# A change to a kernel

A Trainium2 kernel in raw Bass. Each change is traced through the code before it is run; then its result is given, and at the end why.

## The inputs

From the reference program:

~~~python
D_MODEL = 1024
BATCH = 1
SEQ = 512
DEPTH = 2
CTX_LEN = 256
GRID_W = 64
MIX_WIDTH = D_MODEL
GLA_HEADS = 4
GLA_DV = MIX_WIDTH // 2 // GLA_HEADS
GLA_DK = GLA_DV // 2
GLA_RANK = 16
GLA_TAU = 16.0
GLA_CHUNK = 64
GLA_K_W = GLA_HEADS * GLA_DK
GLA_V_W = GLA_HEADS * GLA_DV
FOURIER_GROUPS = 4
FOURIER_WIDTH = MIX_WIDTH // 4
CONV_GROUPS = 4
CONV_WIDTH = MIX_WIDTH - GLA_V_W - FOURIER_WIDTH
CONV_K = 3
FFN_HIDDEN = -(-8 * D_MODEL // (3 * 256)) * 256
RMS_EPS = 1e-6
N_MOD = 6
STATE_COLS = GLA_K_W + GLA_V_W + 2 * GLA_RANK
IN_COLS = STATE_COLS + GLA_K_W + GLA_V_W + FOURIER_WIDTH + 3 * CONV_WIDTH
STATE_SPLITS = [GLA_K_W, GLA_K_W + GLA_V_W, GLA_K_W + GLA_V_W + GLA_RANK]
kernel_name = "hybrid_gla_fourier_conv_dit_block"
_drawn_inputs = setup_inputs
def setup_inputs(seed: int = 0) -> dict:
    key = jax.random.key(seed)
    ks = jax.random.split(key, 24)
    f32 = jnp.float32
    D = D_MODEL
    def nrm(k, shape, scale):
        return jax.random.normal(k, shape, f32) * scale
    def gain(k, shape):
        return 1.0 + 0.05 * jax.random.normal(k, shape, f32)
    return {
        "x": nrm(ks[0], (BATCH, SEQ, D), 1.0),
        "c": nrm(ks[1], (BATCH, D), 1.0),
        "ctx": nrm(ks[2], (BATCH, CTX_LEN, D), 1.0),
        "c_ctx": nrm(ks[3], (D,), 1.0),
        "w_mod": nrm(ks[4], (DEPTH, D, N_MOD * D), 0.5 * D ** -0.5),
        "b_mod": nrm(ks[5], (DEPTH, N_MOD * D), 0.02),
        "g_mix_pre": gain(ks[6], (DEPTH, D)),
        "g_mix_post": gain(ks[7], (DEPTH, D)),
        "g_ffn_pre": gain(ks[8], (DEPTH, D)),
        "g_ffn_post": gain(ks[9], (DEPTH, D)),
        "w_in": nrm(ks[10], (DEPTH, D, IN_COLS), D ** -0.5),
        "w_dec_f": nrm(ks[11], (DEPTH, GLA_RANK, GLA_K_W), GLA_RANK ** -0.5),
        "b_dec_f": nrm(ks[12], (DEPTH, GLA_K_W), 0.1),
        "w_dec_b": nrm(ks[13], (DEPTH, GLA_RANK, GLA_K_W), GLA_RANK ** -0.5),
        "b_dec_b": nrm(ks[14], (DEPTH, GLA_K_W), 0.1),
        "gla_norm_w": gain(ks[15], (DEPTH, GLA_V_W)),
        "conv_w": nrm(ks[16], (DEPTH, CONV_K, CONV_WIDTH), CONV_K ** -0.5),
        "conv_b": nrm(ks[17], (DEPTH, CONV_WIDTH), 0.02),
        "w_out": nrm(ks[18], (DEPTH, MIX_WIDTH, D), MIX_WIDTH ** -0.5),
        "w_ffn_in": nrm(ks[19], (DEPTH, D, 2 * FFN_HIDDEN), D ** -0.5),
        "w_ffn_out": nrm(ks[20], (DEPTH, FFN_HIDDEN, D), FFN_HIDDEN ** -0.5),
    }
def setup_inputs(seed=0):
    import zlib
    import numpy as np
    out = dict(_drawn_inputs(seed))
    spreads = {}
    factors = {'ctx': 2.79,
     'c_ctx': 4.06,
     'g_mix_post': 3.214,
     'g_ffn_post': 3.18,
     'b_dec_f': 4.914,
     'b_dec_b': 4.862,
     'gla_norm_w': 5.357,
     'conv_b': 8.0}
    for name, (base, spread) in spreads.items():
        noise = np.random.default_rng([zlib.crc32(name.encode()), seed]).standard_normal(out[name].shape)
        drawn = base * np.exp(spread * noise) if base else spread * noise
        out[name] = __import__('jax').numpy.asarray(drawn.astype(out[name].dtype))
    for name, factor in factors.items():
        out[name] = (out[name] * factor).astype(out[name].dtype)
    return out
~~~

## The kernel

This version passes the check below. Parts that the changes do not touch are left out, as marked.

~~~python
import itertools
from contextlib import ExitStack
import numpy as np
import concourse.bass as bass
from concourse import mybir
from concourse.alu_op_type import AluOpType as ALU
F32 = mybir.dt.float32
F32R = mybir.dt.float32r
I32 = mybir.dt.int32
ACT = mybir.ActivationFunctionType
P = 128
DEPTH, D, SEQ, CTX = 2, 1024, 512, 256
TOK = SEQ + CTX
KT = D // P
# ... lines 15 to 17 left out
BLOCKS = (8, 8, 6)
# ... lines 19 to 24 left out
C_F = C_R + VW
C_B, C_C, C_U = C_F + FW, C_F + 2 * FW, C_F + 3 * FW
W_IN = ([("lr", 0, C_LR)] + [("k", j, j * P) for j in range(2)] + [("v", j, KW + j * P) for j in range(4)]
        + [("r", j, C_R + j * P) for j in range(4)] + [("q", j, C_Q + j * P) for j in range(2)]
        + [("f", j, C_F + j * P) for j in range(2)] + [("c", j, C_C + j * P) for j in range(2)]
        + [("u", j, C_U + j * P) for j in range(2)] + [("b", j, C_B + j * P) for j in range(2)])
STATE_NAMES = ("lr", "k", "v")
RAW, RING = 2, 4
STEPS = [(0, 4), (1, 5), (0, 5), (1, 4), (0, 0), (1, 3), (0, 1), (1, 2), (0, 2), (1, 1), (0, 3), (1, 0)]
GROUPS, MW = 3, 2048
DOTS = {0: dict([(x, 3) for x in range(4, 6)] + [(x, 2) for x in range(6, 19)]),
        1: dict([(x, 2) for x in range(4, 13)] + [(x, 1) for x in range(13, 19)])}
FFN_DOTS = {("ffn_in", 0): 3, ("ffn_out", 0): 3, ("ffn_in", 1): 2}
SLOTS = 3
PB, PG, PCW, PCB, PGN, PCOLS = 0, 48, 80, 86, 88, 92
FAST = 4
HALF = TOK // 2
LOW_P, LOW_S = (0, 1, 2, 5, 6), (3, 4)
WHOLE = {0: (1, 1), 1: (1, 2), 6: (2, 2)}
READ_ACT, READ_DVE = (0, 3), (1, 2, 4, 5, 6)
def fast_pairs(b):
    first = sum(BLOCKS[:b])
    return range(max(first, FAST), first + BLOCKS[b])
def normal_pairs(L, b):
    first = sum(BLOCKS[:b])
    return range(first, min(first + BLOCKS[b], FAST) if L == 0 else first + BLOCKS[b])
def tiles_of(L):
    return (4, 5, 0, 1, 2, 3) if L == 0 else (0, 1, 2, 3)
def build_order():
    modk = lambda L, g, ks: order.extend(("modk", L, g, k) for k in ks)
# ... lines 55 to 65 stand in the diff
        more = nxt[0] < DEPTH
        late = lambda m: order.append(("late", L, w, m))
        piece = lambda *ks: modk(1, w, () if w else ks)
        def steps(kind, s, ks):
            if kind == "res":
                order.extend(("res", L, w, s, k) for k in ks)
            elif more:
                order.extend((kind,) + nxt + (s, k) for k in ks)
        def head(j, s, a, b):
            order.append(("head", L, w, j, s, a, b))
        def take(m):
            order.append(("take", L, w, m))
        def ahead(m):
            if (L, w) == (0, 0) or m < RING:
                order.append(("ahead", L, w, m))
        if L == 0:
            late(0)
            order.append(("mean", L, w, 0))
            late(1)
            ahead(0)
            take(0)
            steps("res", 0, (0, 1))
            take(1)
            for i in range(3):
                late(2 + i)
                if not w or i == 0:
                    ahead(1 + i)
                steps("sq", 0, ((0,), (1, 2), (3, 4))[i])
                piece(2 + i)
                steps("res", 0, (2 * i + 2, 2 * i + 3))
# ... lines 96 to 108 left out
            steps("nrm", 0, range(2))
            if not w:
                take(5)
            steps("nrm", 0, (2,))
# ... lines 113 to 116 left out
            steps("nrm", 0, (3, 4))
            take(7)
            ahead(6)
            head(0, 0, 0, 5)
            steps("nrm", 0, (5, 6))
            order.append(("mean", L, w, 1))
            steps("nrm", 0, (7,))
            ahead(7)
            head(0, 0, 5, KT)
            steps("res", 1, range(KT))
            head(1, 0, 0, 5)
# ... lines 128 to 131 left out
            head(1, 0, 5, own)
            steps("sq", 1, range(4, KT))
            head(1, 0, own, KT)
# ... lines 135 to 138 left out
            steps("nrm", 1, range(KT))
            piece(7)
            order.append(("head", L, w, 0, 1))
            if not w:
                order.append(("mturn", 1, w))
            order.append(("head", L, w, 1, 1))
        else:
# ... lines 146 to 164 left out
            if more:
                order.append(("rstd",) + nxt + (0,))
                late(6)
                steps("nrm", 0, range(2))
                take(5)
                steps("nrm", 0, (2,))
                late(7)
                take(6)
                steps("nrm", 0, (3, 4))
                take(7)
                head(0, 0, 0, 5)
                steps("nrm", 0, (5, 6))
                order.append(("mean", L, w, 1))
                steps("nrm", 0, (7,))
                head(0, 0, 5, KT)
                order.append(("head", L, w, 1, 0))
                steps("res", 1, range(KT))
                head(2, 0, 0, 5)
                steps("sq", 1, range(4))
                head(2, 0, 5, KT)
                steps("sq", 1, range(4, KT))
                order.append(("rstd",) + nxt + (1,))
                order.append(("head", L, w, 3, 0))
                steps("nrm", 1, range(KT))
                order.extend(("head", L, w, j, 1) for j in range(4))
# ... lines 190 to 198 left out
    for L in range(DEPTH):
# ... lines 200 to 228 left out
        for a, tt in enumerate(tiles):
            order.append(("score", L, tt))
            if a == 0:
                order.append(("halves", L))
# ... lines 233 to 245 left out
        first = 0
# ... lines 247 to 251 left out
        for b, nb in enumerate(BLOCKS):
            if normal_pairs(L, b):
                order.append(("ffn_in", L, b, first))
# ... lines 255 to 261 left out
            first += nb
# ... lines 263 to 265 left out
def chunks_of(e):
    kind, L = e[0], e[1]
# ... lines 268 to 280 left out
    if kind == "ffn_out":
        first = sum(BLOCKS[:e[2]])
        return [("fout", L, m, first, BLOCKS[e[2]]) for m in range(KT)]
# ... lines 284 to 290 left out
def parts(e):
    both = e[1] == 0 or (e[0] in ("sq", "rstd", "nrm") and e[2] == 0)
# ... lines 293 to 299 left out
class Plan:
    def __init__(self):
        self.n0, self.full, self.before, self.acc = {}, {}, {}, {}
        n, used, kinds, copies, acc = 0, dict.fromkeys(("A0", "A1", "N0", "N1", "G0", "G1"), 0), {}, {}, 0
        g = 0
        for e in ORDER:
# ... lines 306 to 311 left out
            elif kind == "modh" and e[3] == 0:
# ... lines 313 to 319 left out
            elif kind in ("z", "turn", "four"):
# ... lines 321 to 324 left out
                else:
                    units = [f"G{g % 2}"]
# ... lines 327 to 331 left out
            elif kind == "gate":
                units = [f"G{e[3]}"]
# ... lines 334 to 371 left out
PLAN = Plan()
PIECES = [e for e in ORDER if e[0] == "modk"]
PIECE = {e: i for i, e in enumerate(PIECES)}
MTURN = {e: i + 1 for i, e in enumerate(x for x in ORDER if x[0] in ("mturnh", "mturn"))}
COEF = {e: i + 1 for i, e in enumerate(x for x in ORDER if x[0] in ("mturnh", "mturn", "mcoef"))}
# ... lines 377 to 379 left out
LOW_V = (0, 3, 5, 7)
TAKEN = {e: i + 1 for i, e in enumerate(x for x in ORDER if x[:3] == ("take", 1, 1) and x[3] < KT - 1)}
SQ, NRM, RES = ({e: i + 1 for i, e in enumerate(x for x in ORDER if x[0] == kind)} for kind in ("sq", "nrm", "res"))
# ... lines 383 to 386 left out
LOWS = {e: i + 1 for own in (True, False)
        for i, e in enumerate(x for x in ORDER if x[0] == "nrm" and (x[4] in LOW_V) == own)}
# ... lines 389 to 401 left out
KEPT = {n + RING + j: (L, j) for (L, _), n in TWICE.items() for j in range(4)}
FIRST_FFN = PLAN.n0[("ffn_in", 0, 0, 0)]
def replaced(n):
    return n - 2 * RING if n - RING in KEPT else n - RING
def piece_before(p):
    if p < 2:
        return PLAN.n0[("proj", 0, 19)] + RAW + RING - 1
    if PIECES[p][1:] == (1, 0, 7):
        return PLAN.n0[("late", 0, 0, 0)] + 11
    return PLAN.n0[PIECES[p - 2]] + RAW + RING - 1
def tile_before(t):
    L = TILES[t][1]
    if t - (L0_TILES if L else 0) < SLOTS:
        return PLAN.n0[("proj", 1, 0)] + RING if L else PLAN.n0[("proj", 0, 1)] + RAW + RING - 1
    return PLAN.n0[TILES[t - SLOTS]] + RAW + RING
def bass_hybrid_block(nc: bass.Bass, stream, pairs, modh, modw, modv, vecs, xT, pos_row, pos_col, cols, wdec, masks, mats, wide, x_keep, out):
    with ExitStack() as ctx:
# ... lines 419 to 422 left out
        first = ExitStack()
        with first:
            raw0 = sb("raw0", [P, KT, 1024], stack=first)
        h_hi = sb("h_hi", [P, KT, TOK], F32R)
        h_lo = sb("h_lo", [P, KT, TOK], F32R)
        raw = sb("raw", [P, RAW, 1024])
        ring_high, ring_low, pieces_t = ExitStack(), ExitStack(), ExitStack()
        with ring_high:
            w_hi = sb("w_hi", [P, RING, 1024], F32R, stack=ring_high)
        w_place = sb("w_place", [P, RING, 1024])
        with ring_low:
            w_lo = sb("w_lo", [P, RING, 1024], F32R, stack=ring_low)
        w_sum = sb("w_sum", [P, RING, 1024])
# ... lines 436 to 498 left out
            S = sb("S", [P, 2, 12, 2, DV], stack=mix)
# ... lines 500 to 520 left out
        G = [ps("G0", 512), ps("G1", 512)]
# ... lines 522 to 525 left out
        raw_in = [sem(f"raw_in{j}") for j in range(RAW)]
# ... lines 527 to 545 left out
        haff_ready, hhi_ready = sem("haff_ready"), sem("hhi_ready")
        yn_ready, rstd_copied, half_done = sem("yn_ready"), sem("rstd_copied"), sem("half_done")
        hlo_ready_p, hlo_ready_v = sem("hlo_ready_p"), sem("hlo_ready_v")
# ... lines 549 to 553 left out
        coef_step, mrow_ready, mod_turned = sem("coef_step"), sem("mrow_ready"), sem("mod_turned")
# ... lines 555 to 562 left out
        def chunk_at(n):
# ... lines 564 to 569 left out
            return w_hi[:, n % RING, 0:WIDTH[n]], w_lo[:, n % RING, 0:WIDTH[n]]
# ... lines 571 to 580 left out
        def lo_wait(eng, n):
            eng.wait_ge(lo_done, n + 1)
        def read_out(eng, e):
            for u, before in PLAN.before[e]:
                eng.wait_ge(free[u], before + 1)
        def proj(L, name, j):
            return ("proj", L, [w[:2] for w in W_IN].index((name, j)))
        def h_wait(eng, L, w, s, k):
            e = ("nrm", L, w, s, k)
            eng.wait_ge(hlo_ready_v if k in LOW_V else hlo_ready_p, LOWS[e])
        def unit_of(e):
            u = PLAN.before[e][0][0]
            return G[int(u[1])][:, :] if u[0] == "G" else N[:, 512 * int(u[1]):512 * int(u[1]) + 512]
        def sum_bank(e):
            at = PLAN.before[e if e[0] == "mean" else ("sq",) + e[1:4] + (0,)][0][0]
            t0, t1, _ = span(e)
            return {"N0": N[:, 0:t1 - t0], "N1": N[:, 512:512 + t1 - t0], "G0": G[0][:, 0:t1 - t0],
                    "G1": G[1][:, 0:t1 - t0]}[at]
        def rstd_at(e):
            t0, t1, _ = span(e)
            return sum_bank(e) if e in IN_PSUM else rstd[:, t0:t1]
        def sq_at(e):
            s, k = e[3:]
            at = 256 * (1 + k // 2 % 2)
            return sqs[k % 2][:, at:at + CTX] if s else sqs[k % 2][:, 0:span(e)[1]]
        def scaled(e, j):
            t0, t1, _ = span(e)
            return ((N, G[1]) if e[3] else A)[j % 2][:, 0:t1 - t0]
        def square_at(m):
            return N[:, 512:768] if m % 2 else G[0][:, 0:256]
        affine = {k: (N[:, 0:SEQ], A[1][:, 0:SEQ])[i % 2] for i, k in enumerate(LOW_V)}
        def affine_at(e):
            t0, t1, _ = span(e)
            return affine[e[4]][:, 0:t1 - t0] if ("rstd",) + e[1:4] in IN_PSUM and e[4] in LOW_V else y[:, e[4], t0:t1]
        def tile_at(t):
            if t % SLOTS < 2:
                return mraw[:, 0, 1024 * (t % SLOTS):1024 * (t % SLOTS) + 1024]
            return bg[:, :, :].rearrange("p a b -> p (a b)")[:, 0:1024] if t < L0_TILES else mraw[:, 1, 1024:2048]
        def vec_at(v):
            return mraw[:, 1, 1024 * v:1024 * v + 1024]
        def piece_at(p):
            return mraw[:, p % 2, :]
        def half_at(h, k):
            if h == 0:
                return raw0[:, k, :]
            return mraw[:, k // 2, 1024 * (k % 2):1024 * (k % 2) + 1024] if k < 4 else (w_place, w_sum)[k // 2 - 2][:, 2 + k % 2, :]
        def half_bank(h):
            return N[:, 512:768] if h else G[0][:, 0:256]
        def piece_in(p):
            return mod_in[p % 2], 16 * (p // 2 + 1)
        def o_at(b, h):
            pr, hp = divmod(h, 2)
            return A[b][:, hp * 512 + pr * P:hp * 512 + (pr + 1) * P]
        def o_all(b, mean):
            return A[b][:, :].rearrange("p (q m r) -> p q m r", q=2, m=2)[:, :, mean, :]
        def halves_of(L, ch):
            for t0, n, at in ((0, SEQ, 0), (SEQ, CTX, HALF_SEQ))[:1 if L else 2]:
                yield fy[:, ch, t0:t0 + n // 2 + 1], A[ch][:, at:at + n // 2 + 1]
                yield fy[:, ch, t0 + n - 1:t0 + n // 2:-1], A[ch][:, 512 + at + 1:512 + at + n // 2]
        def chunk_kind(n):
            return CHUNKS[n][0]
        def y_all(h, tt):
            return h[:, 0:4, tt * P:(tt + 1) * P].rearrange("p (r q) t -> p q r t", q=2)
        def quarter(t):
            return t.rearrange("p (k t) -> p k t", k=4)
        ring_f = lambda q, pos: f_weight(w_sum, q, pos)
# ... lines 647 to 660 left out
        def ring_half(q, pos):
            b = block_of(q)
            h = (2 * (n_out(b) % RING) + pos) % (2 * RING)
# ... lines 664 to 673 left out
        BANKS = [N[:, 0:HALF], N[:, 512:512 + HALF], G[0][:, 0:HALF], G[1][:, 0:HALF],
# ... lines 675 to 677 left out
            return next(b for b in range(len(BLOCKS)) if q + FAST in fast_pairs(b))
        def in_block(q, pos):
            return 7 * (q + FAST - fast_pairs(block_of(q))[0]) + pos
        def bank(q, pos):
            return BANKS[in_block(q, pos) % 8]
        def readers(b, units):
            last = fast_pairs(b)[-1] - FAST
            uses = [(q, pos) for q in (last - 1, last) for pos in range(7)][-8:]
            uses = [u for u in uses if BANK_UNIT[in_block(*u) % 8] in units]
            return max([got(*u) for u in uses if u[1] in READ_ACT], default=0), max([summed(*u) for u in uses if u[1] in READ_DVE], default=0)
        def got(q, pos):
            return 2 * q + READ_ACT.index(pos) + 1
        def summed(q, pos):
            return 5 * q + READ_DVE.index(pos) + 1
        part, up = mrow[:, 0:HALF], ssq[:, 0:TOK]
        lo_half, hi_half = slice(0, HALF), slice(HALF, TOK)
        block = ctx.enter_context(nc.Block())
        @block.sync
        def _(sp):
            sp.dma_start(par[:, :], cols).then_inc(par_in, 16)
            sp.dma_start(one_d[:, :], wide[:, 256:384]).then_inc(one_in, 16)
            def piece(p):
                sp.wait_ge(tile_used, L0_TILES)
                if p >= 2:
                    sp.wait_ge(mod_used, p - 1)
                sp.dma_start(piece_at(p), modw[p]).then_inc(piece_in(p)[0], 16)
            sp.dma_start(posr[:, :, :], pos_row).then_inc(x_in, 16)
            sp.dma_start(posc[:, :, :], pos_col).then_inc(x_in, 16)
            sp.dma_start(x[:, :, 0:SEQ], xT[:, :, 0:SEQ]).then_inc(x_in, 16)
            def chunk(n):
# ... lines 708 to 719 stand in the diff
                sp.wait_ge(sums_ready, 4 * (q + 1))
            def pair(q):
                if q > 1:
                    pair_read(q - 2)
                if q % 2 == 0:
                    for j in range(2):
                        sp.dma_start(raw[:, j, :], pairs[q, :, j, :]).then_inc(pair_in[0], 16)
                else:
                    if q == 1:
                        sp.wait_ge(mod_used, PIECE[("modk", 1, 0, KT - 1)] + 1)
                    sp.dma_start(m_flat[:, 2 * H4:2 * H4 + 1024], pairs[q, :, 0, :]).then_inc(pair_in[1], 16)
                    for j in (1, 2):
                        sp.dma_start(A_raw(q, 2, j), pairs[q, :, 1, 512 * (j - 1):512 * j]).then_inc(pair_in[1], 16)
            def tile(t):
                if t in (0, L0_TILES):
                    if t:
                        sp.wait_ge(chunk_used, TWICE[0, 1] + KT)
                    if t:
                        sp.wait_ge(mod_used, PIECE[("modk", 1, 0, KT - 1)] + 1)
                    else:
                        sp.wait_ge(half_used, 2 * KT)
                    nv = 1 if t else 2
                    sp.dma_start(mraw[:, 1, 0:1024 * nv], vecs[:, 0:1024 * nv].to_broadcast([P, 1024 * nv])).then_inc(vec_in, 16)
                if t >= SLOTS:
                    sp.wait_ge(tile_used, t - SLOTS + 1)
                sp.dma_start(tile_at(t), modv[t]).then_inc(tile_in[t % SLOTS], 16)
            p, t = 0, 0
            for n in range(N_CHUNKS):
                while t < len(TILES) and tile_before(t) <= n:
                    tile(t)
# ... lines 750 to 761 left out
                if n == FIRST_FFN + RING + 1:
# ... lines 763 to 765 left out
                if n == RAW:
# ... lines 767 to 770 left out
                if n >= RAW:
                    sp.wait_ge(lo_done, n - RAW + 1)
                    chunk(n)
                if n == RING - 1:
# ... lines 775 to 778 left out
        def _(pool):
            done = [0]
            pool.wait_ge(coef_step, 1)
            def low(n, i=None):
# ... lines 783 to 785 left out
                pool.tensor_tensor(lo, like_chunk(n, raw[:, n % RAW, 0:WIDTH[n]]), hi.bitcast(F32),
# ... lines 787 to 791 left out
                    rounds = (same - n) // 4
                    if rounds > 1:
                        with pool.Fori(0, rounds, 1) as i:
                            for j in range(4):
                                low(n + j, i)
                        n += 4 * rounds
                    for m in range(n, same):
                        low(m)
                    done[0] = same
            for e in ORDER:
                if e[0] == "res" and e in YN:
                    low_until(N_CHUNKS)
                    k, (t0, t1, _) = e[4], span(e)
                    pool.wait_ge(rstd_copied, 1)
                    pool.tensor_tensor(y[:, k, t0:t1], y[:, k, t0:t1], rstd[:, t0:t1], ALU.mult).then_inc(yn_ready, 1)
                if e[0] == "fold":
                    low_until(PLAN.n0[("wout", e[1])])
                    T = tokens(e[1])
                    for ch in range(2):
                        pool.wait_ge(four_hi, 2 * e[1] + ch + 1)
                        pool.tensor_tensor(h_lo[:, 4 + ch, 0:T], fy[:, ch, 0:T], h_hi[:, 4 + ch, 0:T].bitcast(F32),
                                           ALU.subtract).then_inc(four_lo, 1)
                if e[0] == "fast":
                    low_until(n_out(e[2]))
                    for pair in fast_pairs(e[2]):
                        q = pair - FAST
                        for pos in LOW_P:
                            lo = f_weight(w_lo, q, pos)
                            src = A_raw(q, *WHOLE[pos]) if pos in WHOLE else ring_f(q, pos)
                            pool.wait_ge(f_hi, 7 * q + pos + 1)
# ... lines 822 to 829 stand in the diff
                    pool.tensor_tensor(h_lo[:, k, t0:t1], y[:, k, t0:t1], h_hi[:, k, t0:t1].bitcast(F32),
                                       ALU.subtract).then_inc(hlo_ready_p, 1)
            low_until(N_CHUNKS)
        @block.tensor
        def _(pe):
            def unit_free(e):
                for u, before in PLAN.before[e]:
                    if before:
                        pe.wait_ge(free[u], before)
            def split_matmul(dst, n, ranges, k, src, first, last):
                (wh, wl), (hi, lo) = k_tile(n, k), src
                for a, b, p in ((wh, hi, 0), (wh, lo, 1), (wl, hi, 2)):
                    for t0, t1, at in ranges:
                        m = pe.matmul(dst[:, at:at + t1 - t0], a, b[:, k, t0:t1], start=(first and p == 0),
                                      stop=(last and p == 2))
                return m
            def project(dst, n, ranges, src, K=KT, ready=None, first=0, own=None):
                for i in own or range(K):
                    k = (first + i) % K
                    if ready:
                        ready(k)
                    m = split_matmul(dst, n, ranges, k, src, i == 0, i == K - 1)
                return m
            def modulate(e):
                _, L, g, k = e
                p, dst = PIECE[e], G[0]
                unit_free(e)
                pe.wait_ge(*piece_in(p))
                for j in range(4):
                    mm = pe.matmul(dst[32 * j:32 * j + 32, 0:512], csil[:, k, :], piece_at(p)[:, 512 * j:512 * j + 512],
# ... lines 860 to 875 left out
            for e in ORDER:
# ... lines 877 to 880 left out
                elif kind == "modh":
                    modulate_half(e)
                elif kind == "mturnh":
# ... lines 884 to 891 left out
                elif kind == "mturn":
                    pe.wait_ge(mrow_ready, MTURN[e])
                    for b in range(4):
                        mm = pe.transpose(G[0][:, b * P:(b + 1) * P], mrow[:, b * P:(b + 1) * P], ident[:, :])
# ... lines 896 to 903 left out
                elif kind == "head":
                    w, j, s = e[2:5]
                    ks = range(*e[5:]) if e[5:] else range(KT)
# ... lines 907 to 911 left out
                    if s == 0 and ks[0] == 0:
# ... lines 913 to 917 left out
                    if e[:5] == ("head", 0, 0, 1, 0) and ks[0] == 0:
                        pe.wait_ge(h_whole, len(LOW_V))
                    m = project(dst, n, own_part(("nrm",) + pre, s), H, ready=lambda k: h_wait(pe, *pre, s, k), own=ks)
                    if ks[-1] == KT - 1 and s == len(parts(("nrm",) + pre)) - 1:
# ... lines 922 to 940 left out
                elif kind == "turn":
# ... lines 942 to 945 left out
                    for tt in range(TT_ALL):
                        m = pe.transpose(G[tt // 4][:, (tt % 4) * P:(tt % 4 + 1) * P], src[:, tt * P:(tt + 1) * P], ident[:, :])
# ... lines 948 to 960 left out
                elif kind == "dstate":
# ... lines 962 to 966 left out
                    for c in range(2):
                        for pr in range(2):
                            for hp in range(2):
                                h, row = 2 * pr + hp, slice(c * 64, c * 64 + 64)
                                m = pe.matmul(G[c][hp * 64:hp * 64 + 64, pr * DV:(pr + 1) * DV],
# ... lines 972 to 983 left out
                elif kind == "dft":
# ... lines 985 to 989 left out
                    s = n0 % RING
# ... lines 991 to 994 left out
                    for ch in range(2):
                        for a, tt in enumerate(tts):
                            for part in range(2):
# ... lines 998 to 1001 left out
                                first = a == 0 if ctx_part else e[2] == 0
                                last = a == 1 if ctx_part else e[2] == 3
                                for p, (l, r) in enumerate(((lhs[0], w_hi), (lhs[0], w_lo), (lhs[1], w_hi))):
                                    m = pe.matmul(dst, l, r[:, s, o:o + w], start=(first and p == 0), stop=(last and p == 2))
                    m.then_inc(chunk_used, 1)
                elif kind == "gate":
# ... lines 1008 to 1010 left out
                    for pr in range(2):
                        m = pe.matmul(G[g][:, pr * 256:(pr + 1) * 256], ls[:, tt, g * KW + pr * P:g * KW + (pr + 1) * P],
# ... lines 1013 to 1053 left out
                elif kind == "wout":
# ... lines 1055 to 1059 left out
                    if L:
                        for j in range(KT):
                            lo_wait(pe, n0 + j)
                            pe.wait_ge(free[f"A{j % 2}"], PLAN.acc[e][j % 2] + j // 2)
                            project(A[j % 2], n0 + j, own_part(e, 0), H, ready=ready, first=4).then_inc(half_done, 1)
                        continue
                    with pe.Fori(0, KT // 4, 1) as i:
                        for j in range(4):
                            pe.wait_ge(lo_done, 4 * i + (n0 + j + 1))
                            pe.wait_ge(free[f"A{j % 2}"], 2 * i + (PLAN.acc[e][j % 2] + j // 2))
                            project(A[j % 2], n0 + j, own_part(e, 0), H, ready=ready, first=4).then_inc(chunk_used, 1)
                elif kind == "ffn_in":
                    first = 4 if e[2] == 0 else 0
# ... lines 1073 to 1076 left out
                    for j in range(4 if L else 2, first):
                        ffn_chunk(j)
                    with pe.Fori(0, (2 * len(normal_pairs(L, e[2])) - first) // 4, 1) as i:
                        for j in range(first, first + 4):
# ... lines 1081 to 1136 left out
                elif kind == "mean":
                    unit_free(e)
                    t0, t1, _ = span(e)
                    sums = sums_before(L, e[2]) + KT * (e[3] + 1)
                    pe.wait_ge(ssq_ready, sums - e[3])
                    m = pe.matmul(sum_bank(e), one_d[:, :], ssq[:, t0:t1], start=True, stop=(e[3] == 0))
                    if e[3]:
                        pe.wait_ge(ssq_ready, sums)
# ... lines 1145 to 1155 left out
        def _(act):
# ... lines 1157 to 1161 left out
            def high(n, i=None, per=4, width=None):
                if n >= N_CHUNKS:
                    return
                r = 16 * (n // RAW + 1)
                act.wait_ge(raw_in[n % RAW], r if i is None else (16 * per // RAW) * i + r)
                width = width or (WIDTH[n] if i is None else 1024)
                src = raw[:, n % RAW, 0:width]
                if n in KEPT:
                    act.activation(chunk_at(n)[0], like_chunk(n, src), ACT.Copy).then_inc(hi_done, 1)
                    return
                if n >= RING:
                    before = replaced(n) + 1
                    act.wait_ge(chunk_used, before if i is None else per * i + before)
                act.activation(w_hi[:, n % RING, 0:width], src, ACT.Copy).then_inc(hi_done, 1)
# ... lines 1176 to 1207 left out
            def fast_pair(b, q, last):
# ... lines 1209 to 1222 left out
                if last:
                    high(n_out(b))
# ... lines 1225 to 1232 left out
                if last:
                    high(n_out(b) + 1)
                else:
                    fast_hi(q + 1, 3)
                    act.wait_ge(f_used, at + 5)
                    fast_hi(q + 1, 4)
                act.wait_ge(f_sum, summed(q, 5))
                act.activation(sil[:, 0:TOK], sil[:, 0:TOK], ACT.Silu).then_inc(f_silu, 1)
                act.wait_ge(f_used, at + 6)
                if last:
                    high(n_out(b) + 2)
                else:
                    fast_hi(q + 1, 5)
                act.wait_ge(f_used, at + 7)
                if last:
                    act.wait_ge(f_lo, 5 * (q + 1))
                    act.wait_ge(sums_ready, 4 * (q + 1))
                    high(n_out(b) + 3)
                else:
                    fast_hi(q + 1, 6)
                act.wait_ge(f_gated, q + 1)
                act.activation(g_hi[:, gp:gp + 1, :], sqb[:, 0:1, :], ACT.Copy).then_inc(ghi_ready, 1)
            for e in ORDER:
                kind, L = e[0], e[1]
                n0, nc_ = PLAN.n0[e], len(chunks_of(e))
                if kind == "modk":
                    if e[3] == KT - 1:
                        at = MTURN[("mturn", L, e[2])]
                        act.wait_ge(mod_used, PIECE[e] + 1)
                        if at > 1:
                            act.wait_ge(mod_turned, at - 1)
                        act.activation(mrow[:, :], G[0][:, 0:512], ACT.Copy).then_inc(mrow_ready, 1)
                elif kind == "modh" and e[3] == KT - 1:
# ... lines 1266 to 1275 stand in the diff
                    if e[2] == 0:
                        act.wait_ge(x_kept, X_KEPT[L])
                    if e[2] == min(DOTS[L]):
                        vec = mraw[:, 1, 0:1024 if L else 2048]
                        act.wait_ge(vec_in, 16 * (L + 1))
                        act.activation(vec, vec, ACT.Silu).then_inc(vec_silu, 1)
                    if L == 0 and (name, j) == ("b", 0):
                        act.wait_ge(tile_used, L0_TILES)
                    if name == "u":
                        high(n0 + RING)
                        continue
                    src = A[PLAN.acc[e]]
                    act.wait_ge(chunk_used, n0 + 1)
                    if name == "lr":
                        half = lambda t, r: t[64 * r:64 * r + 32, 0:T].rearrange("p (a c t) -> p c a t", c=2, t=P)[:, r, :, :]
                        act.activation(half(lrT, 0), half(src, 0), ACT.Copy)
                        act.activation(half(lrT, 1), half(src, 1), ACT.Copy).then_inc(free[f"A{PLAN.acc[e]}"], 1)
                        high(n0 + RING)
                        act.preload_act_table_set(LN_SET)
                        continue
                    dst = {"k": kT[:, j % 2, 0:T], "v": (vst if j < 2 else cgz)[:, j % 2, 0:T], "q": qT[:, j % 2, 0:T],
                           "f": uF[:, j % 2, 0:T], "c": cgz[:, j % 2, 0:T], "b": bg[:, j % 2, 0:T], "r": r_s[:, j, 0:T]}[name]
                    src = src[:, 0:T]
                    if e[2] > 1:
                        dst, src = by_bank(dst, T), out_banks(PLAN.acc[e], T)
                    if name == "r":
                        m = act.activation(dst, src, ACT.Silu)
                    else:
                        m = act.activation(dst, src, ACT.Copy, scale=DK ** -0.5 if name == "q" else 1.0)
                    m.then_inc(free[f"A{PLAN.acc[e]}"], 1)
                    if not (L == 0 and 1 <= e[2] <= 3):
                        high(n0 + RING)
                    if (name, j) == ("r", 3):
                        act.preload_act_table_set(LN_SET)
                elif kind == "z":
# ... lines 1311 to 1315 left out
                    if L == 0 and e[2] % 2:
                        high(n0 - 1 + RING)
                elif kind == "turn":
# ... lines 1319 to 1321 left out
                    for half, (a, b) in enumerate(((0, 4), (4, 6))):
                        m = act.activation(dst[:, a:b, :], G[half][:, 0:(b - a) * P].rearrange("p (a b) -> p a b", b=P), ACT.Copy)
                        m.then_inc(free[f"G{half}"], 1)
# ... lines 1325 to 1335 left out
                elif kind == "dft":
                    if chunk_kind(n0 + RING) == "dft":
                        high(n0 + RING)
# ... lines 1339 to 1351 left out
                elif kind == "gate":
# ... lines 1353 to 1355 left out
                    src = G[g][:, :].rearrange("p (r w t) -> p r w t", r=2, w=2)
# ... lines 1357 to 1364 left out
                    m.then_inc(free[f"G{g}"], 1)
                elif kind == "o":
# ... lines 1367 to 1372 left out
                    for j in (((), (0,), (1,), (2,), (3,), ()) if L == 0 else ((), (0,), (1,), (2,)))[at]:
                        high(PLAN.n0[("wout", L)] + j)
                elif kind == "msq":
# ... lines 1376 to 1383 left out
                    if (L, e[2]) == (1, tiles_of(1)[-1]):
                        high(PLAN.n0[("wout", 1)] + 3)
                    act.wait_ge(yg_ready, q + 1)
                    act.activation(y_all(h_hi, e[2]), rb[:, b, :, :].rearrange("p (q r) t -> p q r t", q=2), ACT.Copy).then_inc(yhi_ready, 1)
                elif kind == "wout":
# ... lines 1389 to 1391 left out
                    for j in range(4, 6) if L else ():
                        high(n0 + j)
                    act.wait_ge(ylo_ready, 6 * L + len(tiles_of(L)))
                    for j in range(6, 8) if L else ():
                        high(n0 + j)
# ... lines 1397 to 1400 left out
                    with act.Fori(0, KT // 4, 1) as i:
                        for j in range(4):
                            high(n0 + j + RING, i)
                elif kind == "ffn_in" and L == 0:
                    act.preload_act_table_set("silu_and_others")
                    for q in range(FAST):
                        c = n0 + 2 * q
                        if q < 2:
                            high(c + RING)
# ... lines 1410 to 1415 left out
                        if q == 0:
                            act.wait_ge(hlo_ready_v, LOWS[("nrm", 0, 1, 1, LOW_V[-1])])
                            for k in LOW_V:
# ... lines 1419 to 1421 left out
                        if q < 2:
                            high(c + 1 + RING)
# ... lines 1424 to 1435 left out
                elif kind == "ffn_in":
# ... lines 1437 to 1440 left out
                    def gate_pair(q, i=None):
                        c, at = n0 + 2 * q, 0 if i is None else i
                        high(c + RING, i)
# ... lines 1444 to 1447 left out
                        high(c + 1 + RING, i)
# ... lines 1449 to 1451 left out
                    first = 2 if e[2] == 0 else 0
                    for q in range(first):
                        gate_pair(q)
                    with act.Fori(0, (nb - first) // 2, 1) as i:
                        for q in range(first, first + 2):
                            gate_pair(q, i)
                elif kind == "ffn_out" and n0 + KT + RING > N_CHUNKS:
                    for j in range(RING):
                        high(n0 + j + RING)
                elif kind == "ffn_out" and L == 0 and e[2] < 2:
                    for j in range(4):
                        high(n0 + j + RING)
                    for j in range(4):
                        first_hi(e[2] + 1, j)
                elif kind == "ffn_out" and L == 0:
                    act.wait_ge(f_used, 7 * (HID - FAST))
                    for j in range(RING):
# ... lines 1469 to 1472 left out
                        high(n0 + j + RING)
                elif kind == "ffn_out":
                    with act.Fori(0, KT // 4, 1) as i:
                        for j in range(4):
                            high(n0 + j + RING, i, width=WIDTH[n0] if e[2] == 2 else None)
# ... lines 1478 to 1484 left out
                elif kind == "ahead":
                    high(TWICE[e[1:3]] + KT + e[3] if e[1:3] in TWICE else PLAN.n0[("late",) + e[1:]] + RING)
# ... lines 1487 to 1491 left out
                elif kind == "sq":
                    s, k = e[3:]
                    t0, t1, _ = span(e)
                    first = e[1] == 0 and e[2] == 0
                    if first and s:
                        act.wait_ge(ctx_in, 16)
                    act.wait_ge(xnew_ready, k + 1 if first else KT + RES[before_pre(e)])
# ... lines 1499 to 1506 left out
                elif kind == "nrm":
                    k, (t0, t1, v) = e[4], span(e)
                    act.wait_ge(haff_ready, NRM[e])
                    dst = h_hi if k in LOW_V else y
                    m = act.activation(dst[:, k, t0:t1], affine_at(e), ACT.Identity, bias=coef[:, L, 3 * e[2], k, v:v + 1])
                    if k not in LOW_V:
# ... lines 1513 to 1515 left out
                    if e[1:4] == (0, 1, 0) and k in LOW_V:
                        act.activation(y[:, k, t0:t1], affine_at(e), ACT.Identity,
                                       bias=coef[:, L, 3, k, v:v + 1]).then_inc(h_whole, 1)
                elif e == ("head", -1, 1, 0, 1):
                    for j in range(RAW, RING):
                        high(j)
                elif kind == "keep":
                    s = e[2]
                    t0, t1, _ = parts(("nrm", L, 0))[s]
# ... lines 1525 to 1536 left out
        def _(dve):
# ... lines 1538 to 1549 left out
            def gather(L, g):
                a, b = 16 * g, 16 * g + 16
                src = G[0][:, 0:512].rearrange("p (m r) -> p m r", r=32)
# ... lines 1553 to 1555 left out
            def coefficients(L, a, b):
# ... lines 1557 to 1565 left out
                m.then_inc(coef_step, 1)
# ... lines 1567 to 1644 left out
            for e in ORDER:
# ... lines 1646 to 1654 left out
                elif kind == "mturnh":
# ... lines 1656 to 1663 left out
                    dve.wait_ge(free[unit], PLAN.before[("modh", 0, h, 0)][0][1] + 1)
# ... lines 1665 to 1668 left out
                    m.then_inc(coef_step, 1)
                    dve.wait_ge(coef_step, COEF[e])
                elif kind == "mturn":
# ... lines 1672 to 1676 left out
                    dve.wait_ge(coef_step, COEF[e])
# ... lines 1678 to 1692 left out
                elif kind == "mcoef":
# ... lines 1694 to 1699 left out
                    dve.wait_ge(coef_step, COEF[e])
# ... lines 1701 to 1744 left out
                elif kind == "dstate":
# ... lines 1746 to 1748 left out
                    for c in order:
# ... lines 1750 to 1754 left out
                        for pr in range(2):
                            m = dve.scalar_tensor_tensor(S[:, g, after, pr, :], S[:, g, at, pr, :],
                                                         dec[:, e[2], 2 * pr + c:2 * pr + c + 1],
                                                         G[c][:, pr * DV:(pr + 1) * DV], ALU.mult, ALU.add)
                            if pr == 1:
                                m.then_inc(free[f"G{c}"], 1)
                            elif final:
                                m.then_inc(free[f"G{1 - c}"], 1)
                        dve.wait_ge(free[f"G{c}"], PLAN.before[e][c][1] + 1)
# ... lines 1764 to 1777 left out
                elif kind == "halves":
# ... lines 1779 to 1840 left out
                elif kind in ("wout", "ffn_out"):
# ... lines 1842 to 1848 left out
                    sums = sums_before(L, int(kind == "ffn_out"))
# ... lines 1850 to 1861 left out
                    else:
                        square = N[:, 512:512 + t1 - t0].rearrange("p (a t) -> p a t", a=1)
                        total = sqb[:, 1:2, t0:t1]
                        for j in range(KT):
# ... lines 1866 to 1875 left out
                            dve.wait_ge(ssq_ready, sums + j + 1)
# ... lines 1877 to 1911 left out
                elif kind == "ffn_in" and L == 0:
                    for q in range(FAST):
# ... lines 1914 to 1918 left out
                        dve.tensor_tensor(gate, gate, u_out, ALU.mult).then_inc(free["A1"], 1)
# ... lines 1920 to 1924 left out
                        if q == 0:
                            dve.wait_ge(hhi_ready, NRM[("nrm", 0, 1, 1, KT - 1)])
                            dve.wait_ge(h_whole, 2 * len(LOW_V))
# ... lines 1928 to 1943 left out
                elif kind == "ffn_in":
# ... lines 1945 to 1951 left out
                        dve.tensor_tensor(sil[:, 0:T], sil[:, 0:T], A[1][:, own:own + T], ALU.mult).then_inc(free["A1"], 1)
# ... lines 1953 to 1956 left out
                    first = 2 if e[2] == 0 else 0
                    for q in range(first):
                        gate_pair(q)
                    with dve.Fori(0, (nb - first) // 2, 1) as i:
                        for q in range(first, first + 2):
                            gate_pair(q, i)
                elif kind == "res":
                    w, s, k = e[2:]
                    t0, t1, v = span(e)
                    if k == 0:
                        if (L, w) in X_BACK:
                            dve.wait_ge(x_back, X_BACK[L, w])
                        dve.wait_ge(rstd_ready, RSTD[("mean", L, w, s)])
                    gate = coef[:, L, 3 * w + 2, k, v:v + 1]
                    mean = ("mean", L, w, s)
                    if mean in IN_PSUM and e not in YN:
                        prod = scaled(e, k // 2 if e[1:4] == (1, 1, 1) else k)
                        link(dve.scalar_tensor_tensor(prod, y[:, k, t0:t1], gate, rstd_at(mean), ALU.mult, ALU.mult))
                        dve.tensor_tensor(x[:, k, t0:t1], prod, x[:, k, t0:t1], ALU.add).then_inc(xnew_ready, 1)
                        if e == ("res", 1, 0, 1, KT - 1):
                            marked(free["N1"])
                    else:
                        if e in YN:
                            dve.wait_ge(yn_ready, YN[e])
                        else:
                            link(dve.tensor_tensor(y[:, k, t0:t1], y[:, k, t0:t1], rstd[:, t0:t1], ALU.mult))
                        dve.scalar_tensor_tensor(x[:, k, t0:t1], y[:, k, t0:t1], gate, x[:, k, t0:t1], ALU.mult,
                                                 ALU.add).then_inc(xnew_ready, 1)
                elif kind == "nrm":
                    w, s, k = e[2:]
                    t0, t1, v = span(e)
                    if k == 0:
                        dve.wait_ge(rstd_ready, RSTD[("rstd", L, w, s)])
                    at = ("rstd", L, w, s)
                    if e[1:4] == (0, 1, 0) and k in LOW_V[2:]:
# ... lines 1992 to 1998 stand in the diff
                                dve.wait_ge(h_whole, LOW_V.index(j) + 1)
                            dve.scalar_tensor_tensor(h_lo[:, j, t0:t1], affine_at(e[:4] + (j,)), coef[:, L, 3 * w, j, v:v + 1],
                                                     h_hi[:, j, t0:t1].bitcast(F32), ALU.add,
                                                     ALU.subtract).then_inc(hlo_ready_v, 1)
                    if k == KT - 1 and at in IN_PSUM:
                        if e[1:4] == (0, 1, 0):
                            dve.wait_ge(h_whole, 3)
                        marked(free["G1"])
                        before = ("mean", L, w - 1, 0) if w else ("mean", L - 1, 1, 0)
                        if before in IN_PSUM:
                            marked(free["N0"])
def stream_layout(a):
    out = np.zeros((N_CHUNKS, P, 1024), np.float32)
    ang = lambda n: 2 * np.pi * (np.outer(np.arange(n), np.arange(n)) % n) / n
    dft = {}
    for n in (SEQ, CTX):
        s = 1.0 / np.sqrt(n * 64.0)
        dft[n] = (np.cos(ang(n)) * s, -np.sin(ang(n)) * s)
    def tile(w, k0, K, m):
        return w[k0 * P:(k0 + K) * P, m:m + P].reshape(K, P, -1).transpose(1, 0, 2)
    for e in ORDER:
        for i, c in enumerate(chunks_of(e)):
            dst = out[PLAN.n0[e] + i]
            if c[0] == "dft":
                n, tts, h = (SEQ, (c[1],), HALF_SEQ) if c[1] < 4 else (CTX, (0, 1), HALF_CTX)
                for i, (s, q) in enumerate(itertools.product(tts, range(2))):
                    dst[:, i * h:(i + 1) * h] = dft[n][q][s * P:(s + 1) * P, 0:h]
                continue
            name = {"in": "w_in", "out": "w_out", "fin": "w_ffn_in", "fout": "w_ffn_out"}[c[0]]
            w = a[name][c[1]]
# ... lines 2029 to 2061 left out
    before, after = same & (s_ <= t_), same & (s_ >= t_)
# ... lines 2063 to 2082 left out
def kernel(**inputs):
# ... lines 2084 to 2100 left out
    arrays = {
        "stream": stream_layout(a),
        "pairs": pair_layout(a),
        "modh": half_layout(a),
# ... lines 2105 to 2125 left out
~~~

## The check

Each version is built for the chip and then run in the instruction-level simulator with its race detector on. The run must end, and the outputs must be finite and agree with the reference within bounds. A version can fail by a data race, a semaphore race, a deadlock, NaN or inf, wrong values, a read of memory that it has not written, or a refusal by the build. The simulator fills memory that was never written with NaN and refuses most reads of bytes that still belong to an earlier tile.

## Change 1, to the kernel above

~~~diff
--- before.py
+++ after.py
@@ -55,11 +55,12 @@
     order = [("pos", 0)]
     sums = lambda part: [("sq", 0, 0, part, k) for k in range(KT)] + [("rstd", 0, 0, part)]
     order += sums(0)
-    for h in range(2):
-        order += [("modh", 0, h, k) for k in range(KT)] + [("mturnh", 0, h)]
-        order += [("nrm", 0, 0, 0, k) for k in range(4 * h, 4 * h + 4)]
-    order += [("head", -1, 1, 0, 0)] + sums(1) + [("head", -1, 1, 1, 0)]
-    order += [("nrm", 0, 0, 1, k) for k in range(KT)]
+    halves = lambda h, ks: [("modh", 0, h, k) for k in ks]
+    features = lambda s, ks: [("nrm", 0, 0, s, k) for k in ks]
+    order += halves(0, range(KT)) + [("mturnh", 0, 0)] + features(0, range(4))
+    order += halves(1, range(5)) + [("head", -1, 1, 0, 0, 0, 4)] + halves(1, range(5, KT)) + [("mturnh", 0, 1)]
+    order += features(0, range(4, KT)) + [("head", -1, 1, 1, 0, 0, 4), ("head", -1, 1, 0, 0, 4, KT)]
+    order += sums(1) + [("head", -1, 1, 1, 0, 4, KT)] + features(1, range(KT))
     order += [("head", -1, 1, j, 1) for j in range(2)]
     def tail(L, w):
         nxt = (L, 1) if w == 0 else (L + 1, 0)
@@ -708,12 +709,11 @@
                 sp.dma_start(raw[:, n % RAW, 0:WIDTH[n]], stream[n, :, 0:WIDTH[n]]).then_inc(raw_in[n % RAW], 16)
             for h in range(2):
                 for k in range(KT):
-                    if (h, k) == (1, KT - 1):
-                        chunk(0)
+                    if (h, k) in ((1, 0), (1, KT - 1)):
+                        chunk(min(k, 1))
                     sp.dma_start(half_at(h, k), modh[h, k]).then_inc(half_in[KT * h + k], 16)
                     if (h, k) == (0, 1):
                         sp.dma_start(ident[:, :], wide[:, 512:640]).then_inc(ident_in, 16)
-            chunk(1)
             sp.dma_start(x[:, :, SEQ:TOK], xT[:, :, SEQ:TOK]).then_inc(ctx_in, 16)
             def pair_read(q):
                 sp.wait_ge(f_lo, 5 * (q + 1))
@@ -822,8 +822,10 @@
                             if pos == 2:
                                 pool.wait_ge(sums_ready, 4 * q + 4)
                             pool.tensor_tensor(lo, src, f_weight(w_hi, q, pos).bitcast(F32), ALU.subtract).then_inc(f_lo, 1)
+                if e == ("nrm", 0, 0, 0, 4):
+                    pool.wait_ge(coef_step, 2)
                 if e[0] == "nrm" and e[4] not in LOW_V:
-                    asked = (RAW if e[3] else e[4] // 4) if PLAN.n0[e] == 0 else RING if e[1] else RING - 1
+                    asked = (RAW if e[3] else 1 + e[4] // 4) if PLAN.n0[e] == 0 else RING if e[1] else RING - 1
                     low_until(PLAN.n0[e] + asked - (e[1:4] == (0, 1, 0) and e[4] <= 4 or e[1:4] == (1, 0, 0) and e[4] <= 2))
                     k, (t0, t1, _) = e[4], span(e)
                     pool.wait_ge(hhi_ready, NRM[e])
@@ -1266,10 +1268,8 @@
                     h = e[2]
                     act.wait_ge(half_used, KT * (h + 1))
                     act.activation(mrow[:, 256 * h:256 * h + 256], half_bank(h), ACT.Copy).then_inc(mrow_ready, 1)
-                elif e == ("mturnh", 0, 1):
-                    high(0)
-                elif e == ("head", -1, 1, 0, 0):
-                    high(1)
+                elif kind == "mturnh":
+                    high(e[2])
                 elif kind == "proj":
                     name, j, _ = W_IN[e[2]]
                     T = tokens(L, name)
@@ -1992,7 +1992,8 @@
                         dve.wait_ge(h_whole, LOW_V.index(k) - 1)
                     dve.scalar_tensor_tensor(affine_at(e), x[:, k, t0:t1], coef[:, L, 3 * w + 1, k, v:v + 1],
                                              rstd_at(at), ALU.mult, ALU.mult).then_inc(haff_ready, 1)
-                    for j in ((k - 1, k) if k == KT - 1 else (k - 1,)):
+                    first = e[1:4] == (0, 0, 0)
+                    for j in ((k - 1, k) if k == KT - 1 or first and k == 3 else () if first and k == 4 else (k - 1,)):
                         if j in LOW_V:
                             dve.wait_ge(hhi_ready, NRM[("nrm", L, w, s, j)])
                             if e[1:4] == (0, 1, 0):
~~~

### Trace

1. The hunks in order.
 - `build_order`: the 16 half tiles, the features of part 0 and the first two heads are interleaved. Heads ("head",-1,1,j,0) are split into k 0..3 and k 4..7, and `sums(1)` moves later. This touches half banks G0 and N1, accumulators A0/A1 and features `h_hi`/`h_lo`.
 - sync: chunk 0 is now loaded before half (1,0) and chunk 1 before half (1,7).
 - gpsimd: a wait `coef_step` >= 2 is added before feature 4, and `asked` becomes 1 + k//4.
 - scalar: `high(0)` runs at mturnh 0 and `high(1)` at mturnh 1.
 - vector: the low part of feature 3 is written at k=3 instead of k=4, for (0,0,0) only.

2. Can the new sync order overwrite a half tile? Chunks 0 and 1 fill `raw[:, 0]` and `raw[:, 1]`. Half 0 lies in `raw0`. Half 1 lies in `mraw` for k 0..3 and in rows 2 and 3 of `w_place` and `w_sum` for k 4..7. Neither chunk load has a slot to wait for, since `raw` is a separate tensor. `raw_in[0]` and `raw_in[1]` get 16 each, which is what `high(0)` and `high(1)` ask. This closes.

3. Do `high` and `low` keep their counts? Scalar: mturnh 0 gives `hi_done` 1 and mturnh 1 gives 2, before features 4..7. Pool: at feature 1, 1 + 0 = 1, so `low(0)`. At feature 2 it is the same. At feature 4, after `coef_step` 2, 1 + 1 = 2, so `low(1)`. At part 1, `RAW` = 2 adds nothing. `COEF` numbers mturnh 0 as 1 and mturnh 1 as 2, and the vector queue increments once for each. The pool wait can be met, because mturnh 1 needs only head 0 over k 0..3 on the PE queue, and that needs `low(0)` and features 0..3.

4. Can the early head deadlock on feature 3? Head 0 over k 0..3 stands before halves 5..7 of h=1, so the PE needs `h_wait` for k=3 before it finishes mturnh 1. LOW_V is (0, 3, 5, 7), so k=3 wants `hlo_ready_v` >= 2.
 - k=1 gives j=0, count 1.
 - k=3 gives j in (2, 3), count 2.
 - k=4 gives (), k=6 gives j=5, count 3.
 - k=7 gives j in (6, 7), count 4.
 Without the last hunk, count 2 would need k=4, which is behind mturnh 1 on the vector queue. With it there is no cycle. At k=3 the wait on `hhi_ready` is for the activation of k=3, which needs only `haff_ready` 4, already issued.

5. Does splitting the head break accumulation? `project` starts on `i == 0` and stops on `i == K - 1`, with i from `own`. Head 0 runs i 0..3, then 4..7, and head 1 likewise, each in its own bank. The Trainium skill's PSUM page ties a `first_mm` clear to the bank and quadrants it writes. Half 1 matmuls between the pieces write N1, so they clear nothing in A0. This closes.

6. Which banks do the features use meanwhile? `affine = {k: (N[:, 0:SEQ], A[1][:, 0:SEQ])[i % 2] ...}` over LOW_V gives 0 to N0, 3 to A1, 5 to N0, 7 to A1. `affine_at` uses them if the rstd of that part is in `IN_PSUM`. That definition is left out. Printed signs: half 1 uses N1 instead of G1, consistent with an rstd held in G1. The release at k=7 also tests `("mean", L - 1, 1, 0)`, which for L=0 is a mean that does not exist, so the membership test there suits (0,0,0).

7. Is A1 free of feature scratch when head 1 begins? Before the change, PE order was head 0 over all eight k, then head 1. The wait for k=7 asked `hlo_ready_v` 4, and that increment comes with the vector instruction that reads the k=7 affine in A1. Head 1 therefore wrote A1 only after the last reader. The scalar read was before it through `hhi_ready`.

8. After the change, PE order is head 0 (0..3), halves 5..7, mturnh 1, head 1 (0..3), head 0 (4..7). By head 1's first matmul, the h waits reach only k=3: `hlo_ready_v` 2. Chunk 1's `lo_done` 2 comes from `low(1)`, which pool runs ahead of its feature 4. It orders nothing about vector k=7. The vector queue at that time is past mturnh 1, with k=4, 5, 6 and 7 to do.

9. Does another wait hold it? The printed A1 guard, `if e[:5] == ("head", 0, 0, 1, 0) and ks[0] == 0: pe.wait_ge(h_whole, len(LOW_V))`, names layer 0 only. It also shows that j=1 needs the feature scratch finished. `h_whole` is raised for (0,1,0) and not for (0,0,0). The vector side at k=7 has no printed wait on the PE before writing `affine_at`. The lines setting head's `dst` and the first-use waits are left out. No printed release covers A1 for this scratch; at k=7 only G1 and perhaps N0 are marked.

10. Follow the bytes: head 1 puts `project` results for 512 columns into A1 with `start` at k=0 and leaves the group open. Vector k=7 writes 512 fp32 to the same bank, scalar reads it for `h_hi`, and vector reads it for `h_lo`. The PE matmuls over k 0..3 and this write have nothing between them. The skill's PSUM page says different engines on one bank and quadrant at once collide and must be guarded by semaphore. Even without overlap, the partial sums would be replaced or the affine corrupted.

11. Remaining places: `sums(1)` now follows feature 7. Part 1 features keep their order, so `LOWS` and `NRM` agree. `half_used` still counts 8 and 16.

12. Weighing: the counts and the feature-3 cycle close. The open fault is A1, shared by the k=7 scratch and the early first piece of head 1, which holds if part 0's rstd is in PSUM and j=1 accumulates in A1. Both are indicated but not printed. The forecast is a data race on that bank, ahead of any value comparison.

Verdict before the run: it fails with a data race (chance of passing: 35 in 100).

### Result

The version failed with a data race.

~~~text
PsumBankConflict: PSUM bank conflict (core 0): DVE WRITE(A1) and the earlier PE WRITE(A1) both use PSUM bank 2, partitions 0-31, and nothing orders them: the earlier instruction is PE instruction #92 and engine DVE is only synchronized with PE instructions through #88.
Prior Instruction I-1351 :  PE Matmult wait:S[hlo_ready_p]>=1 out=[dt.float32@A1_set:[[1024, 128], [1, 512]]] in=[dt.float32r@h_hi_set+768:[[6144, 128], [1, 512]], dt.float32r@w_hi_set+1152:[[4096, 128], [1, 128]]] start_tensor_calc=False stop_tensor_calc=False tile_size=(128, 128) tile_position=(0, 0) 
Current Instruction I-11940 : DVE TensorScalarPtr out=[dt.float32@A1_set:[[1024, 128], [1, 512]]] in=[dt.float32@x_set+5376:[[6144, 128], [1, 512]], dt.float32@coef_set+30:[[192, 128], [1, 1]], dt.float32@G1_set:[[512, 128], [1, 512]]] op0=AluOpType.mult reverse0=False op1=AluOpType.mult reverse1=False apply_transpose=False is_tensor_scalar_addr=False is_scalar_tensor_tensor=True is_tensor_tensor_scan=False negate_second_output=False  update:S[haff_ready]++1
~~~

## Trying a fix

Steps 8 to 10 found it: `coef_set+30` and `x_set+5376` mark feature 7's vector write, `w_hi_set+1152` chunk 1 at k=1, so PE #92 is head 1's early piece in A1. Head 0's second piece must precede it, supplying the `hlo_ready_v` 4 wait.

~~~diff
--- before.py
+++ after.py
@@ -60,5 +60,5 @@
     order += halves(0, range(KT)) + [("mturnh", 0, 0)] + features(0, range(4))
     order += halves(1, range(5)) + [("head", -1, 1, 0, 0, 0, 4)] + halves(1, range(5, KT)) + [("mturnh", 0, 1)]
-    order += features(0, range(4, KT)) + [("head", -1, 1, 1, 0, 0, 4), ("head", -1, 1, 0, 0, 4, KT)]
+    order += features(0, range(4, KT)) + [("head", -1, 1, 0, 0, 4, KT), ("head", -1, 1, 1, 0, 0, 4)]
     order += sums(1) + [("head", -1, 1, 1, 0, 4, KT)] + features(1, range(KT))
     order += [("head", -1, 1, j, 1) for j in range(2)]
~~~

Head 0's second piece waits for `hlo_ready_v` 4, which the last vector reader of A1 raises, and only then does head 1 start. Head 0 itself accumulates in A0, and features 4 to 7 need nothing from either later piece, so no cycle appears. The remaining risk is a fault hidden so far, in the bank that `sums(1)` takes or in left-out head lines; the same order of pieces in the printed tails weighs against it. Chance of passing: 85 in 100.

The patched version passed the check.

The run confirms that the swap leaves no fault the check sees; the patched version was not run on a chip. It cures the fault: head 1's first matmul into A1 now follows the k=7 wait. Given up is the overlap of head 1's k 0..3 with features 4 to 7; the early piece of head 0 and the interleaved halves stay. That head 0 accumulates in A0 is a guess at left-out lines.

## Why change 1 failed

The rule is one PSUM bank, two engines, no order. Before the change, head 0's k=7 wait on the PE queue came ahead of all of head 1, and it kept head 1 out of A1 while the bank was feature scratch. `sums(1)` stood between the two heads as well, which step 7 leaves out.

A chip would be harmed: the PSUM page gives `PSUM_COLLISION` with dropped writes or wrong reads, and without overlap the affine value replaces head 1's open partial sum.

The trace in hindsight. The forecast was right, by the right cause. Steps 7 and 8 decided it. Recounted, the low parts reach 1, 2, 3, 4 at k=1, 3, 6, 7, as step 4 says.

Step 11 misleads in the word "now" of "`sums(1)` now follows feature 7": it already followed feature 7, and all of head 0, before the change; what moved ahead of it is head 1's first piece alone. The patched version keeps that move and only puts the rest of head 0 in front of it.

Steps 6, 9 and 12 rested on left-out lines for `IN_PSUM` and the head's `dst`. The message settles both: rstd in G1, and head 1 and the k=7 affine both in A1. No second fault showed.

To carry over. When an accumulation is split so that its first piece is issued earlier, list every scratch use of its PSUM bank and check whether the last reader was ordered only by waits that now come after that first piece.
